# A change to a kernel

A Trainium2 kernel in Tile for eight cores. Each change is traced through the code before it is run; then its result is given, and at the end why.

## The inputs

From the reference program:

~~~python
D_MODEL = 2048
BATCH = 1
SEQ = 256
DEPTH = 1
N_HEADS = 8
HEAD_DIM = 64
ATTN_W = N_HEADS * 2 * HEAD_DIM
Q_BLOCK = 128
CONV_CH = 1024
CONV_WIDTH = 31
NUM_BUCKETS = 32
MAX_DISTANCE = 128
D_FF = 5632
N_IN = 3 * ATTN_W + 2 * CONV_CH + 2 * D_MODEL
NEG_INF = -1e30
kernel_name = "hybrid_diffattn_conformer_conv_gated"
_first_inputs = setup_float32
_narrow_inputs = setup_float32
~~~

The reference program's inputs, by name, type and shape, before any split over the cores:

~~~text
x: bfloat16 [1, 256, 2048]
ffn1_norm_g: bfloat16 [1, 2048]
ffn1_w_gate: bfloat16 [1, 2048, 5632]
ffn1_w_up: bfloat16 [1, 2048, 5632]
ffn1_w_down: bfloat16 [1, 5632, 2048]
mix_norm_g: bfloat16 [1, 2048]
w_in: bfloat16 [1, 2048, 9216]
rel_bias_table: bfloat16 [32, 8]
lambda_q1: bfloat16 [1, 64]
lambda_k1: bfloat16 [1, 64]
lambda_q2: bfloat16 [1, 64]
lambda_k2: bfloat16 [1, 64]
attn_head_norm_g: bfloat16 [1, 128]
w_attn_branch: bfloat16 [1, 1024, 2048]
conv_dw_w: bfloat16 [1, 31, 1024]
conv_dw_b: bfloat16 [1, 1024]
conv_ln_g: bfloat16 [1, 1024]
conv_ln_b: bfloat16 [1, 1024]
w_conv_branch: bfloat16 [1, 1024, 2048]
w_out: bfloat16 [1, 2048, 2048]
ffn2_norm_g: bfloat16 [1, 2048]
ffn2_w_gate: bfloat16 [1, 2048, 5632]
ffn2_w_up: bfloat16 [1, 2048, 5632]
ffn2_w_down: bfloat16 [1, 5632, 2048]
final_norm_g: bfloat16 [2048]
~~~

## The kernel

This version passes the check below.

~~~python
import numpy as np
import ml_dtypes
import concourse.bass as bass
from concourse import mybir
BF = mybir.dt.bfloat16
F32 = mybir.dt.float32
ET = mybir.EngineType
F16 = mybir.dt.float16
I32 = mybir.dt.int32
ACT = mybir.ActivationFunctionType
ALU = mybir.AluOpType
AX = mybir.AxisListType
AXES = ("core_a", "core_b", "hbm")
GROUPS = [list(range(8))]
TOK = 16
def input_shard_spec():
    col = (None, None, AXES)
    row = (None, AXES, None)
    return {
        "ffn1_w_gate": col,
        "ffn1_w_up": col,
        "ffn1_w_down": row,
        "ffn2_w_gate": col,
        "ffn2_w_up": col,
        "ffn2_w_down": row,
        "w_attn_branch": col,
        "w_conv_branch": col,
        "w_out": row,
        "rel_bias_table": (None, AXES),
        "conv_dw_w": col,
        "conv_dw_b": (None, AXES),
        "conv_ln_g": (None, AXES),
        "conv_ln_b": (None, AXES),
    }
def _bucket(n):
    n = np.asarray(n)
    nf = np.maximum(n, 1).astype(np.float32)
    large = 16 + (np.log(nf / np.float32(16)) / np.float32(np.log(8.0)) * np.float32(16)).astype(np.int32)
    return np.where(n < 16, n, np.minimum(large, 31))
def _consts():
    c = np.zeros((128, 416), np.float32)
    c[:, :128] = np.eye(128)
    t = np.arange(128) % TOK
    c[np.arange(128), 128 + t] = 0.25
    c[np.arange(128), 144 + t] = 0.5
    c[np.arange(128), 287 - np.arange(128)] = 1.0
    c[:, 288:] = np.kron(np.eye(TOK), np.ones((8, 8)))
    rel = 255 - np.arange(384)
    onehot = np.zeros((33, 384), np.float32)
    onehot[_bucket(np.maximum(rel, 0)), np.arange(384)] = 1.0
    onehot[:, rel < 0] = 0.0
    onehot[32, rel < 0] = -1e30
    return c.astype(ml_dtypes.bfloat16), onehot.astype(ml_dtypes.bfloat16)
class Kernel:
    def __init__(self, tc, ins, outs):
        self.tc, self.nc, self.ins, self.out = tc, tc.nc, ins, outs[0]
    def load_gu(self, name, piece, W, sg, su):
        nc, ins = self.nc, self.ins
        g = ins[f"{name}_w_gate"][0].rearrange("(c p) f -> p c f", p=128)
        u = ins[f"{name}_w_up"][0].rearrange("(c p) f -> p c f", p=128)
        f0, w = ((0, 384), (384, 320))[piece]
        q = nc.sync
        for kg in range(4):
            t = self.wpool.tile([128, 4, 2 * w], BF, name=f"w{piece}{kg}", tag=f"w{piece}{kg}")
            up = (w, 384) if piece == 0 else (384, 256)
            for c in range(0, 4):
                for step, dst, src in ((sg, slice(0, w), g[:, :, f0 : f0 + w]), (su, slice(up[0], up[0] + up[1]), u[:, :, f0 : f0 + up[1]])):
                    if c % step == 0:
                        q.dma_start(out=t[:, c : c + step, dst], in_=src[:, kg * 4 + c : kg * 4 + c + step, :])
            if piece == 1:
                q.dma_start(out=t[:, :, 320:384], in_=u[:, kg * 4 : kg * 4 + 4, f0 + 256 : f0 + 320])
            W[piece, kg] = t
    def load_down(self, name, w, tiles):
        d = self.ins[f"{name}_w_down"][0]
        for c in range(0, 2048, w):
            for j in range(5):
                self.nc.sync.dma_start(out=tiles[j][:, c : c + w], in_=d[j * 128 : j * 128 + 128, c : c + w])
            self.nc.sync.dma_start(out=self.dtail[0:64, c : c + w], in_=d[640:704, c : c + w])
        return tiles + [self.dtail[:]]
    def out_cols(self, t, kk, i):
        return t.rearrange("f (c k p) -> f k c p", k=2, p=128)[:, kk, 4 * i : 4 * i + 4, :]
    def lhs_gu(self, W, c, j):
        kg, cc = c // 4, c % 4
        if j < 3:
            t = W[0, kg]
            return t[:, cc, j * 128 : (j + 1) * 128], t[:, cc, 384 + j * 128 : 512 + j * 128]
        t = W[1, kg]
        if j < 5:
            o = (j - 3) * 128
            return t[:, cc, o : o + 128], t[:, cc, 384 + o : 512 + o]
        return (t[:, cc, 256:384],)
    def gu_matmul(self, W, j, rhs, n, acc=None, cs=range(16)):
        nc = self.nc
        if acc is None:
            acc = self.acc.tile([128, 2, 256], F32, name="acc", tag="acc")
        for c in cs:
            for i, l in enumerate(self.lhs_gu(W, c, j)):
                nc.tensor.matmul(
                    acc[:, i, 0:n], l, rhs(c), start=(c == 0 and i == 0), stop=(c == 15), skip_group_check=True
                )
        return acc
    def gu_epilogue(self, acc, j, act, lo, n):
        for f in self.gu_steps(acc, j, act, lo, n):
            f()
    def gu_steps(self, acc, j, act, lo, n):
        nc = self.nc
        P = 128 if j < 5 else 64
        G = acc[0:P, 0, 0:n]
        U = acc[:, 1, 0:n] if j < 5 else acc[64:128, 0, 0:n]
        th = self.tmp.tile([128, 256], F32, name="th", tag="f1", bufs=8)
        tm = self.tmp.tile([128, 256], F32, name="tm", tag="f1", bufs=8)
        return (
            lambda: nc.scalar.activation(th[0:P, 0:n], G, ACT.Tanh, scale=0.5),
            lambda: nc.vector.scalar_tensor_tensor(tm[0:P, 0:n], th[0:P, 0:n], 1.0, G, ALU.add, ALU.mult),
            lambda: nc.vector.tensor_tensor(act[0:P, lo : lo + n], tm[0:P, 0:n], U, ALU.mult),
        )
    def down(self, D, acts, h, n, part, mid=None):
        nc = self.nc
        ps = self.mm.tile([128, 512], F32, name="mm", tag="mm")
        for j in range(6):
            if mid and j == mid[0]:
                mid[1]()
            nc.tensor.matmul(ps[:], acts[j][:, h * 128 : (h + 1) * 128], self.out_cols(D[j], n // 2, n % 2), start=(j == 0), stop=(j == 5))
        self.evac(part[:, n * 512 : (n + 1) * 512], ps[:], n)
    def evac(self, out, in_, n):
        if n % 2 == 0:
            self.nc.vector.tensor_copy(out, in_)
        else:
            self.nc.scalar.copy(out, in_)
    def send(self, out, in_, **kw):
        sem = self.cc.sems[self.nsem]
        self.nsem += 1
        inc = self.cc.remote_dma_broadcast_einops(out, in_, remote_sem=sem, **kw)
        self.cc.wait_inc(sem, inc, acquire=[out])
    def a2a(self, part, recv, kk):
        s = slice(kk * 1024, (kk + 1) * 1024)
        self.send(recv[kk][:], part[:, s], rearrange="R (S t) c -> S (R t) c")
    def reduce(self, recv, sel, resid, g, kk, st=None, mid=None):
        nc = self.nc
        if st is None:
            xn = self.res.tile([128, 16, TOK], F32, name="xn", tag="xn")
            xg = self.tmp.tile([128, 16, TOK], F32, name="xg", tag="f1", bufs=8)
            sq = self.tmp.tile([128, 16, TOK], F32, name="sq", tag="f1", bufs=8)
            s1 = self.tmp.tile([128, 2, TOK], F32, name="s1", tag="s1")
            st = xn, s1, xg, sq
        xn, s1, xg, sq = st
        ps = self.sm.tile([128, 8, TOK], F32, name="red", tag="sm")
        for c in range(8):
            nc.tensor.matmul(ps[:, c, :], recv[kk][:, c * 128 : c * 128 + 128], sel, start=True, stop=True, skip_group_check=True)
        s = slice(kk * 8, kk * 8 + 8)
        nc.vector.tensor_tensor(xn[:, s, :], ps[:], resid[:, s, :], ALU.add)
        nc.scalar.activation(sq[:, s, :], xn[:, s, :], ACT.Square)
        gk = g.rearrange("p (c k) -> p k c", k=2)[:, kk, :]
        if mid:
            mid()
        nc.vector.tensor_reduce(s1[:, kk, :], sq[:, s, :].rearrange("p c t -> p t c"), AX.X, ALU.add)
        nc.gpsimd.tensor_tensor(xg[:, s, :], xn[:, s, :], gk.unsqueeze(2).to_broadcast([128, 8, TOK]), ALU.mult)
        return st
    def powm(self, out, in_, scale, eps):
        nc = self.nc
        p = out.shape[0]
        nc.vector.tensor_scalar(out, in_, scale, eps, ALU.mult, ALU.add)
        nc.gpsimd.tensor_tensor(out, out, self.mhalf[0:p, :], ALU.pow)
    def norm_b1(self, s1, eps=1e-6):
        nc = self.nc
        ps = self.sm.tile([TOK, 1], F32, name="ssb", tag="sm")
        for kk in range(2):
            nc.tensor.matmul(ps[:], s1[:, kk, :], self.ones[:, 0:1], start=(kk == 0), stop=(kk == 1))
        r = self.tmp.tile([TOK, 1], F32, name="ry", tag="ry")
        self.powm(r[:], ps[:], 1.0 / 2048, eps)
        return r
    def norm_b2(self, r, xg, hall):
        nc = self.nc
        ps = self.sm.tile([128, TOK], F32, name="ssc", tag="sm")
        nc.tensor.matmul(ps[:], r[:].to_broadcast([TOK, 128]), self.identf[0:TOK, 0:TOK], start=True, stop=True)
        hp = self.pay.tile([128, 16, TOK], F16, name="hp", tag="hp")
        nc.vector.tensor_tensor(hp[:], xg[:], ps[:].unsqueeze(1).to_broadcast([128, 16, TOK]), ALU.mult)
        self.send(hall[:], hp[:].rearrange("p c t -> p (c t)"), repeat="R p f -> S p R f")
    def run(self):
        tc, nc, ins = self.tc, self.nc, self.ins
        cb, oh = _consts()
        d_cb, self.d_oh = nc.inline_tensor(cb, "k_cb"), nc.inline_tensor(oh, "k_oh")
        toep = nc.dram_tensor("toep", [1, 384], BF)
        with (
            tc.sbuf_pool(name="w", bufs=1) as self.wpool,
            tc.sbuf_pool(name="cst", bufs=1) as cst,
            tc.sbuf_pool(name="rx", bufs=1) as rx,
            tc.sbuf_pool(name="tok", bufs=4) as tokp,
            tc.sbuf_pool(name="tmp", bufs=2) as self.tmp,
            tc.sbuf_pool(name="pay", bufs=2) as self.pay,
            tc.sbuf_pool(name="res", bufs=4) as self.res,
            tc.sbuf_pool(name="act", bufs=1) as actp,
            tc.psum_pool(name="acc", bufs=3) as self.acc,
            tc.psum_pool(name="mm", bufs=2) as self.mm,
            tc.psum_pool(name="sm", bufs=3) as self.sm,
        ):
            recv = [[[rx.tile([128, 1024], BF, name=f"rv{s}{h}{k}") for k in range(2)] for h in range(2)] for s in range(2)]
            hall = [[rx.tile([128, 8, 256], F16, name=f"hl{s}{h}") for h in range(2)] for s in range(2)]
            mix = [hall[1][h][:].bitcast(BF).rearrange("p r f -> p (r f)").rearrange("p (i r f) -> p i r f", i=2, r=8) for h in range(2)]
            oall = [mix[h][:, 0, :, :] for h in range(2)]
            uall = [mix[h][:, 1, :, :] for h in range(2)]
            stat = [rx.tile([128, 8, 2], F32, name=f"st{h}") for h in range(2)]
            self.rst = [rx.tile([128, 8], F32, name=f"rst{h}") for h in range(2)]
            recv.append(recv[0])
            hall.append(hall[0])
            shared = [t[:] for s in recv[:2] for h in s for t in h]
            shared += [t[:] for s in hall[:2] for t in s] + [t[:] for t in self.rst + stat]
            self.mhalf = cst.tile([128, 1], F32, name="mhalf")
            nc.gpsimd.memset(self.mhalf[:], -0.5)
            warm = cst.tile([128, 1], F32, name="warm")
            nc.scalar.activation(warm[:], self.mhalf[:], ACT.Tanh)
            xt = [tokp.tile([128, 2048], BF, name="tokt", tag="tokt") for _ in range(2)]
            cbt = cst.tile([128, 416], BF, name="cbt")
            for h in range(2):
                for k in range(2):
                    s = slice(k * 1024, (k + 1) * 1024)
                    nc.sync.dma_start(out=xt[h][:, s], in_=ins["x"][0, h * 128 : (h + 1) * 128, s])
                if h == 0:
                    nc.sync.dma_start(out=cbt[:], in_=d_cb[:, :])
            self.ident = ident = cbt[:, 0:128]
            sel_ffn, sel_out = cbt[:, 128:144], cbt[:, 144:160]
            gnm = ("ffn1_norm_g", "mix_norm_g", "ffn2_norm_g", "final_norm_g")
            self.ones = ones = cst.tile([128, 128], F32, name="ones")
            nc.gpsimd.memset(ones[:], 1.0)
            rows = cst.tile([103, 128], BF, name="rows")
            nc.gpsimd.memset(rows[:], 0.0)
            nc.scalar.dma_start(out=rows[0:16, :], in_=ins["ffn1_norm_g"][0].rearrange("(c p) -> c p", p=128))
            tab = cst.tile([33, 1], BF, name="tab")
            nc.gpsimd.memset(tab[:], 1.0)
            self.identf = cst.tile([128, 128], F32, name="identf")
            self.mask = cst.tile([128, 128], F32, name="mask")
            self.gfT = cst.tile([128, 256], BF, name="gfT")
            self.cbt = cbt
            self.flip = cbt[:, 160:288]
            self.oht = cst.tile([33, 384], BF, name="oht", tag="oht")
            W1 = {}
            self.load_gu("ffn1", 0, W1, 2, 2)
            self.load_gu("ffn1", 1, W1, 4, 4)
            pid = nc.sync.partition_id()
            with tc.collective(replica_groups=GROUPS, shared_outs=shared, sems=32) as self.cc:
                self.nsem = 0
                with tc.manual_schedule(engines={ET.PE}):
                    self.body(xt, ident, W1, pid, recv, hall, oall, uall, stat, actp, cst, tokp, rows,
                              sel_ffn, sel_out, tab, toep)
    def body(self, xt, ident, W1, pid, recv, hall, oall, uall, stat, actp, cst, tokp, rows,
             sel_ffn, sel_out, tab, toep):
        tc, nc, ins = self.tc, self.nc, self.ins
        ones = self.ones
        h0 = self.wpool.tile([128, 16, 256], F16, name="h0", tag="h0wb")
        xh = [tokp.tile([128, 2048], F16, name="xh", tag="tokt") for _ in range(2)]
        ss = [cst.tile([128, 4], F32, name=f"ss{h}") for h in range(2)]
        xr = [cst.tile([128, 1], F32, name=f"xr{h}") for h in range(2)]
        xd = [cst.tile([128, 128], F16, name=f"xd{h}") for h in range(2)]
        g1 = cst.tile([128, 16], F32, name="g1")
        def sq_act(h, a, b, i):
            nc.scalar.activation(xh[h][:, a:b], xt[h][:, a:b], ACT.Square, accum_out=ss[h][:, i : i + 1])
        def x_scale(h, n):
            nc.vector.tensor_reduce(xr[h][:], ss[h][:, 0:n], AX.X, ALU.add)
            self.powm(xr[h][:], xr[h][:], 1.0 / 2048, 1e-6)
            nc.vector.tensor_scalar(xd[h][:], ident, xr[h][:], None, ALU.mult)
        def x_t(h, q):
            ps = (self.mm if q == 3 else self.sm).tile([128, 4, 128], F32, name="xT", tag="mm" if q == 3 else "sm")
            for i in range(4):
                c = q * 4 + i
                nc.tensor.matmul(ps[:, i, :], xt[h][:, c * 128 : c * 128 + 128], xd[h][:], start=True, stop=True, skip_group_check=True)
            dst = h0[:, q * 4 : q * 4 + 4, h * 128 : (h + 1) * 128]
            if q % 2 == 0:
                nc.vector.tensor_tensor(dst, ps[:], g1[:, q * 4 : q * 4 + 4].unsqueeze(2).to_broadcast([128, 4, 128]), ALU.mult)
            else:
                for i in range(4):
                    c = q * 4 + i
                    nc.scalar.mul(h0[:, c, h * 128 : (h + 1) * 128], ps[:, i, :], g1[:, c : c + 1])
        acts = [actp.tile([128, 256], BF, name=f"act{j}") for j in range(6)]
        nc.gpsimd.memset(acts[5][64:128, :], 0.0)
        self.dtail = self.wpool.tile([128, 2048], BF, name="dtail", tag="dtail")
        nc.gpsimd.memset(self.dtail[64:128, :], 0.0)
        accs = [self.acc.tile([128, 2, 256], F32, name="acc", tag="acc") for _ in range(3)]
        def p0(h, kg):
            s = slice(h * 128, h * 128 + 128)
            cj = [(c, j) for c in range(kg * 4, kg * 4 + 4) for j in range(3)]
            if kg == 3:
                cj.sort(key=lambda x: x[1])
            for c, j in cj:
                for i, l in enumerate(self.lhs_gu(W1, c, j)):
                    nc.tensor.matmul(accs[j][:, i, s], l, h0[:, c, s], start=(c == 0 and i == 0 and h == 0), stop=(c == 15), skip_group_check=True)
        with tc.manual_schedule(engines={ET.DVE, ET.Activation, ET.Pool}):
            wu = self.mm.tile([128, 128], F32, name="wu", tag="mm")
            for _ in range(11):
                nc.tensor.matmul(wu[:], ones[:], ones[:], start=True, stop=True)
            for k in range(2):
                a = k * 1024
                sq_act(0, a, a + 512, 2 * k)
                s = slice(a + 512, a + 1024)
                nc.vector.scalar_tensor_tensor(xh[0][:, s], xt[0][:, s], 1.0, xt[0][:, s], ALU.mult, ALU.mult, accum_out=ss[0][:, 2 * k + 1 : 2 * k + 2])
            gp = self.sm.tile([128, 16], BF, name="gp", tag="sm")
            nc.tensor.transpose(gp[:], rows[0:16, :], ident[0:16, 0:16])
            x_scale(0, 4)
            nc.vector.tensor_copy(g1[:], gp[:])
            sq_act(1, 0, 1024, 0)
            sq_act(1, 1024, 2048, 1)
            for q in range(4):
                x_t(0, q)
            x_scale(1, 2)
            p0(0, 0)
            for q in range(4):
                x_t(1, q)
            nc.gpsimd.dma_start(out=self.gfT[:], in_=bass.AP(ins["final_norm_g"], 0, [[0, TOK], [256, 8], [1, 256]]))
            for i, nm in enumerate(("mix_norm_g", "ffn2_norm_g", "final_norm_g")):
                src = ins[nm][0] if nm != "final_norm_g" else ins[nm]
                nc.gpsimd.dma_start(out=rows[16 * i + 16 : 16 * i + 32, :], in_=src.rearrange("(c p) -> c p", p=128))
            nc.gpsimd.dma_start(out=tab[0:32, :], in_=ins["rel_bias_table"][:, :])
            nc.gpsimd.dma_start(out=self.oht[:], in_=self.d_oh[:, :])
            nc.gpsimd.dma_start(out=rows[68:99, :], in_=ins["conv_dw_w"][0])
            for i, nm in enumerate(("conv_dw_b", "conv_ln_g", "conv_ln_b", "attn_head_norm_g")):
                nc.gpsimd.dma_start(out=rows[64 + i : 65 + i, :], in_=ins[nm][0:1, :])
            for i, nm in enumerate(("lambda_q1", "lambda_k1", "lambda_q2", "lambda_k2")):
                nc.gpsimd.dma_start(out=rows[99 + i : 100 + i, 0:64], in_=ins[nm][0:1, :])
        nc.gpsimd.tensor_copy(self.identf[:], ident)
        nc.gpsimd.tensor_copy(self.mask[:], self.cbt[:, 288:416])
        xs = [tokp.tile([TOK, 2048], BF, name="xs", tag="tokt") for _ in range(2)]
        for h in range(2):
            nc.sync.dma_start(out=xs[h][:], in_=ins["x"][0, bass.ds(pid * TOK + h * 128, TOK), :])
        p0(1, 0)
        for kg in range(1, 4):
            for h in range(2):
                p0(h, kg)
        for j in range(3):
            self.gu_epilogue(accs[j], j, acts[j], 0, 256)
        d1t = self.wpool.tile([128, 5, 2048], BF, name="wd", tag="wd")
        D1 = self.load_down("ffn1", 1024, [d1t[:, j, :] for j in range(5)])
        win = {}
        wv = ins["w_in"][0].rearrange("(c p) f -> p c f", p=128)
        offs = (("q", 0, 128), ("k", 1024, 128), ("b", 4096, 128), ("a", 3072, 128), ("v", 2048, 128), ("ga", 5120, 256), ("gc", 7168, 256))
        for nm, base, w in offs:
            t = self.wpool.tile([128, 16, w], BF, name=f"win_{nm}", tag=f"win_{nm}")
            n = 2
            for c in range(0, 16, n):
                nc.sync.dma_start(out=t[:, c : c + n, :], in_=wv[:, c : c + n, bass.ds(pid * w + base, w)])
            win[nm] = t
        def gu1(h, j, acc=None):
            a = self.gu_matmul(W1, j, lambda c: h0[:, c, h * 128 : (h + 1) * 128], 128, acc)
            self.gu_epilogue(a, j, acts[j], h * 128, 128)
        def d1(h, n, part, mid=None):
            self.down(D1, acts, h, n, part, mid)
            if n % 2 == 1:
                self.a2a(part, recv[0][h], n // 2)
        def pos(c):
            return c % 2 * 8 + c // 2
        gu1(0, 3, self.mm.tile([128, 2, 256], F32, name="acc", tag="mm"))
        P = self.params(ident, rows, tab, toep, cst)
        gu1(0, 4, self.mm.tile([128, 2, 256], F32, name="acc", tag="mm"))
        P["lam"]()
        gu1(0, 5)
        x0 = [self.res.tile([128, 256], F32, name="x0", tag="xn") for _ in range(2)]
        xp = self.sm.tile([128, 2, 16, TOK], F32, name="xp", tag="sm")
        for h in range(2):
            for c in range(16):
                lhs = xs[h][:, c * 128 : c * 128 + 128]
                nc.tensor.matmul(xp[:, h, pos(c), :], lhs, ident[0:TOK, 0:TOK], start=True, stop=True, skip_group_check=True)
        for h in range(2):
            nc.vector.tensor_copy(x0[h][:], xp[:, h, :, :].rearrange("p c t -> p (c t)"))
        resid = [x0[h][:].rearrange("p (c t) -> p c t", t=TOK) for h in range(2)]
        gu1(1, 3)
        partA = tokp.tile([128, 2048], BF, name="tokt", tag="tokt")
        for n in range(4):
            d1(0, n, partA)
        gmix, g2, conv_b, half_ln, gho, diag, nlam, ubuf, brev = (
            P[k] for k in ("gmix", "g2", "conv_b", "half_ln", "gho", "diag", "nlam", "ubuf", "brev")
        )
        st = {}
        region = tc.manual_schedule(engines={ET.DVE, ET.Activation, ET.Pool})
        region.__enter__()
        partB = tokp.tile([128, 2048], BF, name="tokt", tag="tokt")
        gu1(1, 4)
        r = self.reduce(recv[0][0], sel_ffn, resid[0], gmix, 0)
        acc5 = self.gu_matmul(W1, 5, lambda c: h0[:, c, 128:256], 128)
        steps = self.gu_steps(acc5, 5, acts[5], 128, 128)
        steps[0]()
        wb = self.wpool.tile([128, 2, 8, 256], BF, name="wb", tag="h0wb")
        for i, nm in enumerate(("w_attn_branch", "w_conv_branch")):
            for q in range(0, 8, 2):
                nc.sync.dma_start(out=wb[:, i, q : q + 2, :], in_=ins[nm][0][q * 128 : q * 128 + 256, :].rearrange("(q p) f -> p q f", p=128))
        x1a, s1, xg, _ = self.reduce(recv[0][0], sel_ffn, resid[0], gmix, 1, r, mid=steps[1])
        steps[2]()
        d1(1, 0, partB, (5, lambda: st.update(rA=self.norm_b1(s1))))
        d1(1, 1, partB, (4, lambda: self.norm_b2(st["rA"], xg, hall[0][0])))
        for n in range(2, 4):
            d1(1, n, partB)
        W2 = {}
        wo = self.wpool.tile([128, 2, 2048], BF, name="wo", tag="wd")
        for j in range(2):
            for c in range(0, 2048, 512):
                nc.sync.dma_start(out=wo[:, j, c : c + 512], in_=ins["w_out"][0][j * 128 : j * 128 + 128, c : c + 512])
        self.load_gu("ffn2", 0, W2, 1, 1)
        self.load_gu("ffn2", 1, W2, 1, 2)
        kT = cst.tile([128, 256], F16, name="kT")
        vS = cst.tile([128, 2, 128], BF, name="vS")
        qT = [cst.tile([128, 2, 128], F16, name=f"qT{h}") for h in range(2)]
        for h in range(2):
            nc.gpsimd.memset(qT[h][:], 0.0)
        gt = [cst.tile([128, 4, 128], BF, name=f"gt{h}") for h in range(2)]
        def in_cols(h, ps, nm, o=0, cs=range(16)):
            for c in cs:
                nc.tensor.matmul(ps, win[nm][:, c, o : o + 128], hall[0][h][:, :, pos(c) * 16 : pos(c) * 16 + 16], start=(c == 0), stop=(c == 15), skip_group_check=True)
        def in_q(h):
            st["qk", h] = self.mm.tile([128, 2, 128], F32, name="qk", tag="mm")
            in_cols(h, st["qk", h][:, 0, :], "q")
        def in_k(h):
            in_cols(h, st["qk", h][:, 1, :], "k")
        def evac_qk(h):
            ps = st["qk", h]
            for m in range(2):
                d = slice(64 * m, 64 * m + 64)
                nc.vector.tensor_scalar(qT[h][d, m, :], ps[d, 0, :], 0.125, None, ALU.mult)
            nc.scalar.copy(kT[:, h * 128 : h * 128 + 128], ps[:, 1, :])
        def in_b(h):
            st["ab", h] = self.mm.tile([128, 2, 128], F32, name="ab", tag="mm")
            in_cols(h, st["ab", h][:, 0, :], "b")
        def in_a(h):
            ps = st["ab", h]
            in_cols(h, ps[:, 1, :], "a")
            tb = self.tmp.tile([128, 128], F32, name="tb", tag="f2", bufs=6)
            st["tb", h] = tb
            nc.scalar.activation(tb[:], ps[:, 0, :], ACT.Tanh, scale=0.5)
        def glu(h):
            nc.vector.scalar_tensor_tensor(ubuf[:, 32 + h * 128 : 160 + h * 128], st["tb", h][:], 1.0, st["ab", h][:, 1, :], ALU.add, ALU.mult)
        def in_v(h):
            ps = self.sm.tile([128, 128], F32, name="v", tag="sm")
            in_cols(h, ps[:], "v")
            vT = self.tmp.tile([128, 128], BF, name="vT", tag="vT")
            nc.scalar.copy(vT[:], ps[:])
            st["vT", h] = vT
        def v_t(h):
            ps = self.sm.tile([128, 128], BF, name="vt", tag="sm")
            nc.tensor.transpose(ps[:], st["vT", h][:], ident)
            nc.vector.tensor_copy(vS[:, h, :], ps[:])
        gps, brs = {}, {}
        def gates(h, i, cs=range(16)):
            if i == 0:
                gps[h] = self.acc.tile([128, 4, 128], F32, name="gat", tag="acc")
            in_cols(h, gps[h][:, i, :], "ga" if i < 2 else "gc", (i % 2) * 128, cs)
            if i == 3:
                nc.scalar.activation(gt[h][:], gps[h][:], ACT.Tanh, scale=0.5)
        def scores(h):
            nk = 128 * (h + 1)
            ps = self.acc.tile([128, 2, 256], F32, name="sc", tag="acc")
            for m in range(2):
                nc.tensor.matmul(ps[:, m, 0:nk], qT[h][:, m, :], kT[:, 0:nk], start=(m == 0), stop=False, skip_group_check=True)
            for m in range(2):
                nc.tensor.matmul(ps[:, m, 0:nk], self.flip, brev[:, 256 - nk : 256], start=False, stop=True, skip_group_check=True)
            st["sc", h] = ps
        def soft1(h):
            nk, ps = 128 * (h + 1), st["sc", h]
            s = self.tmp.tile([128, 2, 256], F32, name="s", tag="s", bufs=1)
            nm = self.tmp.tile([128, 2], F32, name="nm", tag="nm")
            nc.vector.tensor_reduce(nm[:], ps[:, :, 0:nk], AX.X, ALU.max, negate=True)
            sm = self.tmp.tile([128, 2], F32, name="smx", tag="smx")
            for m in range(2):
                nc.scalar.activation(s[:, m, 0:nk], ps[:, m, 0:nk], ACT.Exp, bias=nm[:, m : m + 1], accum_out=sm[:, m : m + 1])
            st["s", h] = s, sm
        def soft2(h):
            nk, (s, sm) = 128 * (h + 1), st["s", h]
            rc = self.tmp.tile([128, 2], F32, name="rc", tag="rc")
            nc.vector.reciprocal(rc[:], sm[:])
            nc.vector.tensor_tensor(rc[:, 1:2], rc[:, 1:2], nlam[:], ALU.mult)
            st["rc", h] = rc
            nc.scalar.mul(s[:, 0, 0:nk], s[:, 0, 0:nk], rc[:, 0:1])
        def soft3(h):
            nk, (s, sm), rc = 128 * (h + 1), st["s", h], st["rc", h]
            a = self.tmp.tile([128, 256], BF, name="a", tag="a")
            nc.vector.scalar_tensor_tensor(a[:, 0:nk], s[:, 1, 0:nk], rc[:, 1:2], s[:, 0, 0:nk], ALU.mult, ALU.add)
            st["a", h] = a
        def attn_t(h):
            ps = self.sm.tile([128, 2, 128], BF, name="aT", tag="sm")
            for b in range(h + 1):
                nc.tensor.transpose(ps[:, b, :], st["a", h][:, b * 128 : b * 128 + 128], ident)
            aT = self.tmp.tile([128, 2, 128], BF, name="aTs", tag="aTs")
            nc.vector.tensor_copy(aT[:, 0 : h + 1, :], ps[:, 0 : h + 1, :])
            st["aT", h] = aT
        def attn_pv(h):
            ps = self.sm.tile([128, 128], F32, name="oT", tag="sm")
            for b in range(h + 1):
                nc.tensor.matmul(ps[:], st["aT", h][:, b, :], vS[:, b, :], start=(b == 0), stop=(b == h))
            sq = self.tmp.tile([128, 128], F32, name="osq", tag="f2", bufs=6)
            so = self.tmp.tile([128, 1], F32, name="so", tag="so")
            nc.scalar.activation(sq[:], ps[:], ACT.Square, accum_out=so[:])
            self.powm(so[:], so[:], 1.0 / 128, 1e-5)
            st["so", h] = so, ps
        def attn_on(h):
            so, ps = st["so", h]
            on = self.tmp.tile([128, 128], BF, name="on", tag="on")
            nc.vector.tensor_scalar(on[:], ps[:], so[:], None, ALU.mult)
            st["o", h] = on
        def attn_n(h):
            ps = self.sm.tile([128, 128], BF, name="oss", tag="sm")
            nc.tensor.transpose(ps[:], st["o", h][:], ident)
            op = self.pay.tile([128, 128], BF, name="op", tag="op")
            nc.vector.tensor_scalar(op[:], ps[:], gho[:], None, ALU.mult)
            self.send(oall[h], op[:], repeat="R p f -> S p R f")
        def conv(h, taps):
            if 0 in taps:
                st["cv", h] = self.mm.tile([128, 128], F32, name="cv", tag="mm")
            for t in taps:
                o = 2 + h * 128 + t
                nc.tensor.matmul(st["cv", h][:], diag[:, t, :], ubuf[:, o : o + 128], start=(t == 0), stop=(t == 30), skip_group_check=True)
        def conv_y(h):
            ps = st["cv", h]
            y = self.tmp.tile([128, 2, 128], F32, name="y", tag="f1", bufs=8)
            nc.vector.tensor_scalar(y[:, 0, :], ps[:], conv_b, None, ALU.add)
            nc.scalar.activation(y[:, 1, :], ps[:], ACT.Square, bias=conv_b)
            st["y", h] = y
        def conv_stat(h):
            ps = self.sm.tile([128, 2], F32, name="cs", tag="sm")
            for i in range(2):
                nc.tensor.matmul(ps[:, i : i + 1], st["y", h][:, i, :], ones[:, 0:1], start=True, stop=True, skip_group_check=True)
            row = self.pay.tile([128, 2], F32, name="row", tag="row")
            nc.vector.tensor_scalar(row[:], ps[:], 1.0 / 1024, None, ALU.mult)
            self.send(stat[h][:], row[:], repeat="R p f -> S p R f")
        def ln1a(h):
            mv = self.tmp.tile([128, 2], F32, name="mv", tag="mv")
            v = self.tmp.tile([128, 1], F32, name="vv", tag="vv")
            nc.vector.tensor_reduce(mv[:], stat[h][:].rearrange("p r f -> p f r"), AX.X, ALU.add)
            nc.vector.scalar_tensor_tensor(v[:], mv[:, 0:1], mv[:, 0:1], mv[:, 1:2], ALU.mult, ALU.subtract)
            nc.vector.tensor_scalar(v[:], v[:], 0.0, -1.0, ALU.min, ALU.mult)
            self.powm(v[:], v[:], 1.0, 1e-5)
            st["mv", h] = mv, v
        def ln2(h):
            ps = self.sm.tile([128, 2, 128], F32, name="cl", tag="sm")
            mv, v = st["mv", h]
            for i, col in enumerate((mv[:, 0:1], v[:])):
                nc.tensor.matmul(ps[:, i, :], col.to_broadcast([128, 128]), self.identf[:], start=True, stop=True, skip_group_check=True)
            z = self.tmp.tile([128, 128], F32, name="z", tag="f2", bufs=6)
            nc.vector.tensor_tensor(z[:], st["y", h][:, 0, :], ps[:, 0, :], ALU.subtract)
            t = self.tmp.tile([128, 128], F32, name="t", tag="f2", bufs=6)
            nc.vector.scalar_tensor_tensor(z[:], z[:], half_ln[:, 0:1], ps[:, 1, :], ALU.mult, ALU.mult)
            nc.scalar.activation(t[:], z[:], ACT.Tanh, bias=half_ln[:, 1:2])
            st["z", h] = z, t
        def ln3(h):
            z, t = st["z", h]
            nc.vector.tensor_scalar(z[:], z[:], half_ln[:, 1:2], None, ALU.add)
            up = self.pay.tile([128, 128], BF, name="up", tag="up")
            nc.vector.scalar_tensor_tensor(up[:], t[:], 1.0, z[:], ALU.add, ALU.mult)
            self.send(uall[h], up[:], repeat="R p f -> S p R f")
        def branch(h, j, i):
            if (h, j) not in brs:
                brs[h, j] = self.mm.tile([128, 2, 128], F32, name="br", tag="mm")
            ps = brs[h, j]
            src = oall[h] if i == 0 else uall[h]
            for r in range(8):
                nc.tensor.matmul(ps[:, i, :], wb[:, i, r, j * 128 : j * 128 + 128], src[:, r, :], start=(r == 0), stop=(r == 7), skip_group_check=True)
        def branch_m(h, j):
            ps = brs[h, j]
            if j == 0:
                st["mg", h] = self.pay.tile([128, 2, 128], BF, name="mg", tag="mg")
            m = self.tmp.tile([128, 2, 128], F32, name="m", tag="f1", bufs=8)
            g = gt[h][:].rearrange("p (i j) t -> p j i t", j=2)[:, j, :, :]
            nc.vector.scalar_tensor_tensor(m[:], g, 1.0, ps[:], ALU.add, ALU.mult)
            nc.vector.tensor_tensor(st["mg", h][:, j, :], m[:, 0, :], m[:, 1, :], ALU.add)
        def outp(h, kks, part, pools):
            ps = {(kk, i): pools[kk][i].tile([128, 512], F32, name="mm", tag="mm" if pools[kk][i] is self.mm else "acc") for kk in kks for i in range(2)}
            def mms(kk, j):
                for i in range(2):
                    nc.tensor.matmul(ps[kk, i][:], st["mg", h][:, j, :], self.out_cols(wo[:, j, :], kk, i), start=(j == 0), stop=(j == 1))
            for kk in kks:
                mms(kk, 0)
            for kk in kks:
                mms(kk, 1)
                for i in range(2):
                    self.evac(part[:, (2 * kk + i) * 512 : (2 * kk + i) * 512 + 512], ps[kk, i][:], i)
                self.a2a(part, recv[1][h], kk)
        in_q(0)
        in_k(0)
        evac_qk(0)
        r = self.reduce(recv[0][1], sel_ffn, resid[1], gmix, 0)
        in_b(0)
        scores(0)
        soft1(0)
        x1b, s1, xg, _ = self.reduce(recv[0][1], sel_ffn, resid[1], gmix, 1, r)
        in_a(0)
        soft2(0)
        glu(0)
        soft3(0)
        in_v(0)
        r = self.norm_b1(s1)
        conv(0, range(0, 17))
        self.norm_b2(r, xg, hall[0][1])
        conv(0, range(17, 31))
        attn_t(0)
        v_t(0)
        conv_y(0)
        gates(0, 0)
        conv_stat(0)
        attn_pv(0)
        gates(0, 1)
        attn_on(0)
        in_b(1)
        attn_n(0)
        in_a(1)
        ln1a(0)
        glu(1)
        in_q(1)
        ln2(0)
        ln3(0)
        conv(1, range(31))
        conv_y(1)
        in_k(1)
        conv_stat(1)
        evac_qk(1)
        gates(0, 2)
        gates(0, 3)
        scores(1)
        soft1(1)
        ln1a(1)
        branch(0, 0, 0)
        branch(0, 0, 1)
        soft2(1)
        branch_m(0, 0)
        in_v(1)
        soft3(1)
        branch(0, 1, 0)
        branch(0, 1, 1)
        branch_m(0, 1)
        v_t(1)
        ln2(1)
        partA = tokp.tile([128, 2048], BF, name="tokt", tag="tokt")
        pools = (self.acc, self.acc), (self.mm, self.mm)
        outp(0, (0,), partA, pools)
        attn_t(1)
        outp(0, (1,), partA, pools)
        ln3(1)
        gates(1, 0)
        attn_pv(1)
        attn_on(1)
        gates(1, 1)
        r = self.reduce(recv[1][0], sel_out, x1a, g2, 0)
        gates(1, 2, range(0, 8))
        x2a, s1, xg, _ = self.reduce(recv[1][0], sel_out, x1a, g2, 1, r)
        gates(1, 2, range(8, 16))
        attn_n(1)
        branch(1, 0, 1)
        r = self.norm_b1(s1)
        gates(1, 3)
        self.norm_b2(r, xg, hall[1][0])
        branch(1, 1, 1)
        branch(1, 0, 0)
        branch_m(1, 0)
        branch(1, 1, 0)
        branch_m(1, 1)
        partB = tokp.tile([128, 2048], BF, name="tokt", tag="tokt")
        outp(1, (0, 1), partB, ((self.acc, self.acc), (self.acc, self.mm)))
        d2t = [self.wpool.tile([128, 2048], BF, name=f"d2_{nm}", tag=f"win_{nm}") for nm in "qkbav"]
        D2 = self.load_down("ffn2", 512, [t[:] for t in d2t])
        def gu2(h, j):
            a = self.gu_matmul(W2, j, lambda c: hall[1][h][:, :, pos(c) * 16 : pos(c) * 16 + 16], 128)
            self.gu_epilogue(a, j, acts[j], h * 128, 128)
        def d2(h, n, part):
            if h == 1 and n == 3:
                for i in range(2):
                    ps = self.sm.tile([128, 256], F32, name="mm", tag="sm")
                    for j in range(6):
                        w = self.out_cols(D2[j], 1, 1)[:, 2 * i : 2 * i + 2, :]
                        nc.tensor.matmul(ps[:], acts[j][:, 128:256], w, start=(j == 0), stop=(j == 5))
                    self.evac(part[:, 1536 + i * 256 : 1792 + i * 256], ps[:], i)
            else:
                self.down(D2, acts, h, n, part)
            if h == 1 and n >= 2:
                o = (n - 2) * 512
                self.send(recv[2][h][1][:, o : o + 512], part[:, 1024 + o : 1536 + o], rearrange="R (S t) c -> S (R t) c")
            elif n % 2 == 1:
                self.a2a(part, recv[2][h], n // 2)
        def gu2h(j, cs, acc=None):
            return self.gu_matmul(W2, j, lambda c: hall[1][0][:, :, pos(c) * 16 : pos(c) * 16 + 16], 128, acc, cs)
        gu2(0, 0)
        gu2(0, 1)
        r = self.reduce(recv[1][1], sel_out, x1b, g2, 0)
        a = gu2h(2, range(0, 8))
        x2b, s1, xg, _ = self.reduce(recv[1][1], sel_out, x1b, g2, 1, r)
        gu2h(2, range(8, 16), a)
        self.gu_epilogue(a, 2, acts[2], 0, 128)
        a = gu2h(3, range(0, 8))
        r = self.norm_b1(s1)
        gu2h(3, range(8, 16), a)
        self.norm_b2(r, xg, hall[1][1])
        self.gu_epilogue(a, 3, acts[3], 0, 128)
        gu2(0, 4)
        gu2(0, 5)
        gu2(1, 0)
        gu2(1, 1)
        partA = tokp.tile([128, 2048], BF, name="tokt", tag="tokt")
        for n in range(4):
            d2(0, n, partA)
        partB = tokp.tile([128, 2048], BF, name="tokt", tag="tokt")
        fx = self.final_add(recv[2][0][0], sel_ffn, x2a, 0)
        gu2(1, 2)
        ss = self.final_x(fx, hall[2][0], 0)
        fx = self.final_add(recv[2][0][1], sel_ffn, x2a, 1)
        gu2(1, 3)
        self.final_x(fx, hall[2][0], 1, ss)
        gu2(1, 4)
        self.final_r(ss, self.rst[0])
        gu2(1, 5)
        d2(1, 0, partB)
        self.final_out(hall[2][0], self.rst[0], 0, tokp)
        for n in range(1, 4):
            d2(1, n, partB)
        fx = self.final_add(recv[2][1][0], sel_ffn, x2b, 0)
        ss = self.final_x(fx, hall[2][1], 0)
        fx = self.final_add(recv[2][1][1], sel_ffn, x2b, 1)
        self.final_x(fx, hall[2][1], 1, ss)
        self.final_r(ss, self.rst[1])
        self.final_out(hall[2][1], self.rst[1], 1, tokp)
        region.__exit__(None, None, None)
    def params(self, ident, rows, tab, toep, cst):
        nc, ones = self.nc, self.ones
        bp = self.sm.tile([1, 384], F32, name="bp", tag="sm")
        nc.tensor.matmul(bp[:], tab[:], self.oht[:], start=True, stop=True)
        brow = cst.tile([1, 384], BF, name="brow")
        nc.vector.tensor_copy(brow[:], bp[:])
        nc.gpsimd.dma_start(out=toep[:, :], in_=brow[:])
        brev = cst.tile([128, 256], BF, name="brev", tag="oht")
        nc.gpsimd.dma_start(out=brev[:], in_=bass.AP(toep, 0, [[1, 128], [1, 256]]))
        cp = self.sm.tile([128, 103], BF, name="cp", tag="sm")
        nc.tensor.transpose(cp[:], rows[:], ident[0:103, 0:103])
        vec = cst.tile([128, 103], F32, name="vec")
        nc.vector.tensor_copy(vec[:], cp[:])
        half_ln = cst.tile([128, 2], F32, name="half_ln")
        nc.vector.tensor_scalar(half_ln[:], vec[:, 65:67], 0.5, None, ALU.mult)
        gho = cst.tile([128, 1], F32, name="gho")
        nc.vector.tensor_scalar(gho[:], vec[:, 67:68], 0.8, None, ALU.mult)
        diag = cst.tile([128, 31, 128], BF, name="diag")
        for t in range(31):
            nc.gpsimd.tensor_scalar(diag[:, t, :], ident, vec[:, 68 + t : 69 + t], 0.5, ALU.mult, ALU.mult)
        lp = cst.tile([64, 2], F32, name="lp")
        for i in range(2):
            nc.vector.tensor_tensor(lp[:, i : i + 1], vec[0:64, 99 + 2 * i : 100 + 2 * i], vec[0:64, 100 + 2 * i : 101 + 2 * i], ALU.mult)
        nlam = cst.tile([128, 1], F32, name="nlam")
        def lam():
            ps = self.sm.tile([128, 2], F32, name="lam", tag="sm")
            nc.tensor.matmul(ps[:], ones[0:64, :], lp[:], start=True, stop=True)
            ls = cst.tile([128, 2], F32, name="ls")
            nc.scalar.activation(ls[:], ps[:], ACT.Exp)
            nc.vector.scalar_tensor_tensor(nlam[:], ls[:, 1:2], -0.2, ls[:, 0:1], ALU.add, ALU.subtract)
        ubuf = cst.tile([128, 32 + 256], BF, name="ubuf")
        nc.gpsimd.memset(ubuf[:, 0:32], 0.0)
        return dict(gmix=vec[:, 16:32], g2=vec[:, 32:48], conv_b=vec[:, 64:65], half_ln=half_ln,
                    gho=gho, diag=diag, nlam=nlam, ubuf=ubuf, brev=brev, lam=lam)
    def final_add(self, recv, sel, resid, kk):
        nc = self.nc
        ps = self.sm.tile([128, 8, TOK], F32, name="red", tag="sm")
        for c in range(8):
            nc.tensor.matmul(ps[:, c, :], recv[:, c * 128 : c * 128 + 128], sel, start=True, stop=True, skip_group_check=True)
        fx = self.pay.tile([128, TOK, 8], BF, name="fx", tag="fx")
        nc.vector.tensor_tensor(fx[:].rearrange("p t c -> p c t"), ps[:], resid[:, kk * 8 : kk * 8 + 8, :], ALU.add)
        return fx
    def final_x(self, fx, recv, kk, ss=None):
        nc = self.nc
        if ss is None:
            ss = self.tmp.tile([128, 2], F32, name="fss", tag="fss")
        ps = self.sm.tile([128, 128], BF, name="fT", tag="sm")
        nc.tensor.transpose(ps[:], fx[:].rearrange("p t c -> p (t c)"), self.ident)
        sq = self.tmp.tile([128, 128], F32, name="fsq", tag="f2", bufs=6)
        nc.scalar.activation(sq[:], ps[:], ACT.Square, accum_out=ss[:, kk : kk + 1])
        fp = self.pay.tile([128, 128], BF, name="fp", tag="fp")
        nc.vector.tensor_tensor(fp[:], ps[:], self.gfT[:, kk * 128 : kk * 128 + 128], ALU.mult)
        out = recv[:].bitcast(BF).rearrange("p r (k f) -> p r k f", k=2)[:, :, kk, :]
        self.send(out, fp[:], repeat="R p f -> S p R f")
        return ss
    def final_r(self, ss, rst):
        nc = self.nc
        ps = self.sm.tile([128, 1], F32, name="fr", tag="sm")
        for kk in range(2):
            nc.tensor.matmul(ps[:], self.mask[:], ss[:, kk : kk + 1], start=(kk == 0), stop=(kk == 1))
        rr = self.pay.tile([128, 1], F32, name="rr", tag="rr")
        self.powm(rr[:], ps[:], 1.0 / 2048, 1e-6)
        self.send(rst[:], rr[:], repeat="R p f -> S p (R f)")
    def final_out(self, recv, rst, h, tokp):
        nc = self.nc
        src = recv[:].bitcast(BF)
        ob = tokp.tile([128, 8, 256], BF, name="ob", tag="tokt")
        dst = self.out[0, h * 128 : (h + 1) * 128, :].rearrange("(r t) (c f) -> (t c) r f", t=TOK, c=8)
        for a, b in ((0, 2), (2, 5), (5, 8)):
            for k in range(a, b):
                o, x, m = ob[:, k, :], src[:, k, :], rst[:, k : k + 1]
                if k in (3, 6):
                    nc.scalar.mul(o, x, m)
                elif k in (4, 7):
                    nc.gpsimd.tensor_scalar(o, x, m, 1.0, ALU.mult, ALU.mult)
                else:
                    nc.vector.tensor_scalar(o, x, m, None, ALU.mult)
            nc.sync.dma_start(out=dst[:, a:b, :], in_=ob[:, a:b, :])
def kernel(tc, ins, outs):
    Kernel(tc, ins, outs).run()
~~~

## The check

Each version is built for the chip and then run in the instruction-level simulator with its race detector on. The run must end, and the outputs must be finite and agree with the reference within bounds. A version can fail by a data race, a semaphore race, a deadlock, NaN or inf, wrong values, a read of memory that it has not written, or a refusal by the build. The simulator fills memory that was never written with NaN and refuses most reads of bytes that still belong to an earlier tile. Tile gives a tile its slot at its first write; tiles of one tag take their slots in the order in which the code first writes them, while other ready work may be reordered; a deadlock over slots is found when the kernel is built.

## Change 1, to the kernel above

~~~diff
--- before.py
+++ after.py
@@ -67,9 +67,10 @@
                 for step, dst, src in ((sg, slice(0, w), g[:, :, f0 : f0 + w]), (su, slice(up[0], up[0] + up[1]), u[:, :, f0 : f0 + up[1]])):
                     if c % step == 0:
                         q.dma_start(out=t[:, c : c + step, dst], in_=src[:, kg * 4 + c : kg * 4 + c + step, :])
-            if piece == 1:
-                q.dma_start(out=t[:, :, 320:384], in_=u[:, kg * 4 : kg * 4 + 4, f0 + 256 : f0 + 320])
             W[piece, kg] = t
+        if piece == 1:
+            for kg in range(4):
+                q.dma_start(out=W[1, kg][:, :, 320:384], in_=u[:, kg * 4 : kg * 4 + 4, f0 + 256 : f0 + 320])
     def load_down(self, name, w, tiles):
         d = self.ins[f"{name}_w_down"][0]
         for c in range(0, 2048, w):
@@ -436,7 +437,7 @@
             nc.vector.tensor_copy(vS[:, h, :], ps[:])
         gps, brs = {}, {}
         def gates(h, i, cs=range(16)):
-            if i == 0:
+            if h not in gps:
                 gps[h] = self.acc.tile([128, 4, 128], F32, name="gat", tag="acc")
             in_cols(h, gps[h][:, i, :], "ga" if i < 2 else "gc", (i % 2) * 128, cs)
             if i == 3:
@@ -628,26 +629,27 @@
         attn_t(1)
         outp(0, (1,), partA, pools)
         ln3(1)
-        gates(1, 0)
+        gates(1, 0, range(0, 8))
         attn_pv(1)
+        gates(1, 0, range(8, 16))
+        gates(1, 1)
         attn_on(1)
-        gates(1, 1)
         r = self.reduce(recv[1][0], sel_out, x1a, g2, 0)
+        attn_n(1)
         gates(1, 2, range(0, 8))
         x2a, s1, xg, _ = self.reduce(recv[1][0], sel_out, x1a, g2, 1, r)
         gates(1, 2, range(8, 16))
-        attn_n(1)
         branch(1, 0, 1)
         r = self.norm_b1(s1)
         gates(1, 3)
         self.norm_b2(r, xg, hall[1][0])
-        branch(1, 1, 1)
         branch(1, 0, 0)
         branch_m(1, 0)
+        branch(1, 1, 1)
         branch(1, 1, 0)
         branch_m(1, 1)
         partB = tokp.tile([128, 2048], BF, name="tokt", tag="tokt")
-        outp(1, (0, 1), partB, ((self.acc, self.acc), (self.acc, self.mm)))
+        outp(1, (0, 1), partB, ((self.mm, self.acc), (self.acc, self.acc)))
         d2t = [self.wpool.tile([128, 2048], BF, name=f"d2_{nm}", tag=f"win_{nm}") for nm in "qkbav"]
         D2 = self.load_down("ffn2", 512, [t[:] for t in d2t])
         def gu2(h, j):
@@ -660,10 +662,14 @@
                     for j in range(6):
                         w = self.out_cols(D2[j], 1, 1)[:, 2 * i : 2 * i + 2, :]
                         nc.tensor.matmul(ps[:], acts[j][:, 128:256], w, start=(j == 0), stop=(j == 5))
-                    self.evac(part[:, 1536 + i * 256 : 1792 + i * 256], ps[:], i)
+                    o = 512 + i * 256
+                    self.evac(part[:, 1024 + o : 1280 + o], ps[:], i)
+                    self.send(recv[2][1][1][:, o : o + 256], part[:, 1024 + o : 1280 + o], rearrange="R (S t) c -> S (R t) c")
             else:
                 self.down(D2, acts, h, n, part)
-            if h == 1 and n >= 2:
+            if h == 1 and n == 3:
+                pass
+            elif h == 1 and n == 2:
                 o = (n - 2) * 512
                 self.send(recv[2][h][1][:, o : o + 512], part[:, 1024 + o : 1536 + o], rearrange="R (S t) c -> S (R t) c")
             elif n % 2 == 1:
~~~

### Trace

1. The hunks in order.
   - `load_gu`: the four tail DMAs into columns 320:384 of the `w1{kg}` tiles move from inside the `kg` loop to after it.
   - `gates`: the `gat` tile (tag `acc`) is created on `h not in gps` instead of `i == 0`.
   - Schedule of half 1: `gates(1, 0)` is split into c 0..7 and 8..15 around `attn_pv(1)`; `attn_on(1)` moves behind `gates(1, 1)`; `attn_n(1)` moves ahead of the second `reduce`; `branch(1, 1, 1)` moves behind `branch_m(1, 0)`.
   - `outp(1, ...)`: pools become mm, acc, acc, acc instead of acc, acc, acc, mm.
   - `d2`, h=1 n=3: one 512-column send becomes two 256-column sends, so one more semaphore.

2. Are all bytes of a piece-1 tile still written? With piece 1, `f0, w` = 384, 320 and `up = (384, 256)`. The gate goes to 0:320 and the up part to 384:640, from u columns 384:640. The moved lines write 320:384 from u columns 640:704, for kg 0, 1, 2, 3. `q`, `u` and `f0` are locals of the whole function, and `W[1, kg]` is set in the loop above. The stationary slice for j=5 is `t[:, cc, 256:384]`, gate tail 256:320 plus up tail 320:384. Both calls with piece 1 run to their end before any code line that issues `gu_matmul` for j=5, so the reader finds a recorded writer and Tile inserts the wait.

3. Can the later tail DMAs block slots when W2 takes the `w1{kg}` slots (bufs=1)? First writes occur in kg order 0..3, each needing the W1 tile's readers to finish. The last of those is `acc5 = self.gu_matmul(W1, 5, ...)`, which is coded before `load_gu("ffn2", ...)`. A tail write goes to a tile that already holds its slot. No reader of W1 depends on a W2 load, so no cycle forms.

4. Does the split `gates(1, 0)` accumulate properly? First call: `1 not in gps`, so a tile [128,4,128] F32 is made, 2048 bytes, one bank. c=0 has start, c=1..7 add. `attn_pv(1)` then writes an `sm` tile, which is another bank. Second call: `1 in gps`, the same tile, c=8..15, start false, stop at 15. PE is in a manual schedule, so program order holds. `gates(1, 1)` begins with start at c=0; per the Trainium skill's PSUM page that clears the bank's written bits and not its data, and column block 0 is complete by then. The same holds for i=2, split 0..7 and 8..15 with no other group of that bank between. For h=0 the first call is `gates(0, 0)`, which creates the tile as before; h=0 and h=1 have separate keys.

5. Is `attn_on(1)` still ahead of `attn_n(1)`? The order is attn_pv, gates, attn_on, reduce kk=0, attn_n. `st["so", 1]` is set in attn_pv and `st["o", 1]` in attn_on, each before its reader. The `oT` bank lives across 8+16 gate matmuls, and its readers Square and the DVE multiply are not dependent on those matmuls.

6. Does the `sm` pool (bufs=3) deadlock? The first-write order is now cl(1), aT, oT, red, oss, red, ssb, ssc. red needs cl's slot, read by DVE in `ln2(1)`, earlier. oss needs aT's slot, released by the `aTs` copy. The second red needs oT's slot, released by Square and by `attn_on(1)`, both earlier in their engines' order. ssb needs the first red's slot, released by the residual add. ssc needs oss, read by the `op` multiply in attn_n, which stands on DVE ahead of the second reduce's add. Every release precedes its claimant in code.

7. Can the earlier `attn_n(1)` send cross a stale reader or a waiting peer? Its target `oall[1]` is the first half of `hall[1][1]`, and `uall[1]` is the other half, so they are disjoint. The full `hall[1][1]` is rewritten only by the last `norm_b2`, whose input needs `recv[1][1]` from every core's `outp(1)`, after their branch reads. The send needs `reduce` kk=0 on DVE to be past, which needs every peer's `outp(0, (0,))` a2a; that is earlier in each core's order. `branch(1, 0, 0)` waits for all peers' `op` sends, none of which waits on a branch of half 1. No cross-core ring results.

8. Does the branch reorder disturb `mm` (bufs=2)? The preceding mm tiles are the two of `outp(0, (1,))`, both evacuated. brs[1,0] is first written by `branch(1, 0, 1)`, then brs[1,1] by `branch(1, 1, 1)`. In brs[1,0] the i=1 group ends at r=7 before the i=0 group's start clears the bits, so its finished data stay. `branch_m(1, 0)` reads both halves afterwards, and needs gt from `gates(1, 3)`, issued earlier. For brs[1,1] the i=1 group is likewise finished before i=0. The `m` tiles on tag f1 and the `mg` tile keep their order.

9. Do the new `outp(1)` pools fit? The dict makes (0,0) mm, (0,1) acc, (1,0) acc, (1,1) acc; `mms(0, 0)` then `mms(1, 0)` write them in that order, and the tag string follows the pool identity. The mm tile takes the slot of brs[1,0], freed by `branch_m(1, 0)`. The three acc tiles follow o0a, o0b and gat1 in that pool: the first two are evacuated, and gat1 is released by Tanh in `gates(1, 3)`. All four can be live at once: one mm bank and three acc banks. The next `gu2(0, 0)` waits for the first acc evacuation, which needs only `mms(0, 1)`, ahead on PE.

10. Do the d2 columns cover the block? i=0: o=512, evac into part 1536:1792, sent to recv 512:768. i=1: o=768, part 1792:2048, recv 768:1024. The n=2 send still has o=0, part 1024:1536, recv 0:512. Together 0:1024, with no overlap. The `pass` arm avoids a second send at n=3, where `n % 2 == 1` would otherwise call a2a; n=1 still reaches a2a. `final_add` reads c=0..7, all 1024 columns, and is coded after the sends with their `wait_inc(..., acquire=[out])`. The old contents of `recv[0][1][1]` were last read in the half-1 `reduce` long before.

11. Does the semaphore count exceed `sems=32`? d1: 4; norm_b2: 4; attn_n, conv_stat, ln3: 6; outp: 4; d2: 2 + 1 + 1 + 2 = 6; final_x: 4; final_r: 2. The total is 30, indices 0..29, and each send has its own semaphore, so no two sends share a wait.

12. Forecast: no step reached a fault. The riskiest new access is the resumed half-group `gates(1, 0, range(8, 16))`, closed by `if h not in gps`, which keeps the same bank and lets c=8 add. Next is the extra send, closed by the count of 30 under 32 and the exact 512+256+256 cover. The version is expected to pass.

Verdict before the run: it passes the check (chance of passing: 91 in 100).

### Result

The version passed the check.

## Why change 1 passed

A near version read memory that it had not written, or went out of bounds:

~~~text
concourse.bass_interp.WorkerFailure: Worker process crashed during simulation: 1 (exit code 1), 2 (exit code 1), 3 (exit code 1), 4 (exit code 1), 5 (exit code 1), 6 (exit code 1), 7 (exit code 1)
Worker 1 raised RuntimeError: Attempt to read data for psum tensor gat_1687 (id: 69) accessed memory that's potentially conflicting with
- mm_1640 (line 561, id: 62)
~~~

From that version to this one:

~~~diff
--- before.py
+++ after.py
@@ -438,5 +438,5 @@
         gps, brs = {}, {}
         def gates(h, i, cs=range(16)):
-            if i == 0:
+            if h not in gps:
                 gps[h] = self.acc.tile([128, 4, 128], F32, name="gat", tag="acc")
             in_cols(h, gps[h][:, i, :], "ga" if i < 2 else "gc", (i % 2) * 128, cs)
~~~

The version passes because `if h not in gps:` makes one `gat` tile per half. This change splits `gates(1, 0)` into c 0..7 and c 8..15. The second call must find the tile that the first call began, since its matmuls have start false at c=8.

The near version kept `if i == 0:`, which is true in both calls, so the second made a fresh `gat` tile. Its first matmul adds onto bytes that this tile never wrote and that still belong to an earlier tile. The message fits this: a read for `gat_1687` conflicts with `mm_1640`, though it does not name the instruction. In the `acc` pool, the tiles named `mm` come from `outp`; the owner is likely a tile of `outp(0, (0,), ...)`. Sums of c 0..7 would have stayed in the abandoned tile.

The rule comes from the code (start only at c=0) and the message; the Trainium skill's PSUM page agrees that a matmul without the first flag adds wherever the written bit is set. Before this change, every i=0 call ran all 16 c at once, so `i == 0` was safe; the split of i=2 never met it. What the near version computes on a chip is not run.

The trace in hindsight. The forecast was right. Step 4 decided it: it followed both calls, found `1 in gps` on the second, and kept one bank through c=8..15; step 12 named the same access as riskiest. Recounted: 30 sends against `sems=32`, columns 512+256+256 = 1024, and 8+16 = 24 gate matmuls between `attn_pv(1)` and `attn_on(1)` all hold. One sentence of step 2 is too wide: the ffn2 call with piece 1 comes after `gu1(0, 5)` and `acc5`, which read W1 at j=5. Each call does precede the j=5 readers of its own tiles, so the step's conclusion holds. The pass settles the doubts on the `sm`, `mm` and `acc` slot order and the two shorter sends for the checker only. No step rested on left-out lines.

To carry over. When a matmul accumulation is split into two calls of a helper that also creates its PSUM tile, check that the creation condition is false on the second call, so the call without start adds to the tile it began.
